# A change to a kernel

A Trainium2 kernel in raw Bass. Each change is traced through the code before it is run; then its result is given, and at the end why.

## The inputs

From the reference program:

~~~python
D_MODEL = 1024
BATCH = 1
SEQ = 256
DEPTH = 1
CHUNK = 64
MIX_WIDTH = D_MODEL
CONV_WIDTH = MIX_WIDTH // 2
CONV_KSIZE = 31
RW_WIDTH = MIX_WIDTH - CONV_WIDTH
RW_HEAD_DIM = 64
RW_HEADS = RW_WIDTH // RW_HEAD_DIM
LORA_W = 64
LORA_A = 64
LORA_G = 128
RW_PROJ = 3 * RW_WIDTH + LORA_W + LORA_A + LORA_G
IN_PROJ = 2 * CONV_WIDTH + RW_PROJ
PEER_HEADS = 8
PEER_NKEYS = 128
PEER_TOPK = 16
PEER_QDIM = 256
PEER_N_EXPERTS = PEER_NKEYS * PEER_NKEYS
PEER_TOKEN_BLOCK = 128
ALPHA = (2.0 * DEPTH) ** 0.25
BETA = (8.0 * DEPTH) ** -0.25
LN_EPS = 1e-5
GN_EPS = 64e-5
MEM_LEN = 256
HEAD_DIM = 64
EPS = 1e-6
CONV_CH = D_MODEL // 4
MOBA_WIDTH = D_MODEL // 2
N_MOBA_HEADS = MOBA_WIDTH // HEAD_DIM
GLA_WIDTH = D_MODEL // 4
N_GLA_HEADS = 4
GLA_DV = GLA_WIDTH // N_GLA_HEADS
GLA_DK = GLA_DV // 2
GLA_KEY_WIDTH = N_GLA_HEADS * GLA_DK
GLA_GATE_RANK = 16
GLA_GATE_NORMALIZER = 16.0
GLA_CHUNK = 64
MOBA_BLOCK = 256
MOBA_TOPK = 3
MOBA_QCHUNK = 32
CONV_K = 3
N_XATTN_HEADS = 4
def setup_inputs(seed=0):
    out = dict(first_inputs(seed))
    for name, value in second_inputs(seed + 1).items():
        if name != "x":
            out[name + "_2"] = value
    return out
def setup_inputs(seed=0):
    import zlib
    import numpy as np
    out = dict(_drawn_inputs(seed))
    spreads = {}
    factors = {'cond_b': 3.762,
     'conv_b': 6.8,
     'conv_ln_g': 8.0,
     'conv_ln_b': 8.0,
     'rw_w2': 8.0,
     'rw_a0': 8.0,
     'rw_kk': 8.0,
     'rw_ka': 7.241,
     'rw_rk': 3.635,
     'rw_lnx_g': 8.0,
     'rw_lnx_b': 8.0,
     'sc_conv_b_2': 6.086,
     'gla_b_gate_2': 8.0,
     'gla_norm_g_2': 3.992,
     'norm_xattn_g_2': 8.0,
     'norm_mem_g_2': 7.272,
     'ffn_conv_b_2': 23.459,
     'norm_ffn_g_2': 8.0}
    for name, (base, spread) in spreads.items():
        noise = np.random.default_rng([zlib.crc32(name.encode()), seed]).standard_normal(out[name].shape)
        drawn = base * np.exp(spread * noise) if base else spread * noise
        out[name] = __import__('jax').numpy.asarray(drawn.astype(out[name].dtype))
    for name, factor in factors.items():
        out[name] = (out[name] * factor).astype(out[name].dtype)
    return out
~~~

## The kernel

This version passes the check below. Parts that the changes do not touch are left out, as marked.

~~~python
from contextlib import ExitStack
import math
import concourse.bass as bass
from concourse import mybir
F32 = mybir.dt.float32
U32 = mybir.dt.uint32
F32R = mybir.dt.float32r
ALU = mybir.AluOpType
ACT = mybir.ActivationFunctionType
AX = mybir.AxisListType.X
P = 128
SEQ = 256
D = 1024
# ... lines 14 to 24 left out
PEER_H = 8
TOPK = 16
# ... lines 27 to 38 left out
LAST = SEQ // P * PEER_H - 1
# ... lines 40 to 116 left out
    bank_of, before = {}, {}
# ... lines 118 to 170 left out
def block_kernel(nc, A, out):
    ctx = ExitStack()
    with ctx:
        sems, counts = {}, {}
        def sem(name):
            if name not in sems:
                sems[name] = ctx.enter_context(nc.semaphore(name))
            return sems[name]
# ... lines 179 to 212 left out
        iota = sb("iota", [P, TOPK])
# ... lines 214 to 216 left out
        keep_mu = sb("keep_mu", [P, 14])
        keep_ka = sb("keep_ka", [P, 4])
        eps = sb("eps", [P, 4])
        st = sb("st", [P, 64])
        mem_kv = sb("mem_kv", [P, 4 * SEQ])
        m_k, m_v = (mem_kv[:, 2 * SEQ * i:2 * SEQ * (i + 1)].rearrange("p (a b) -> p a b", a=2) for i in range(2))
        silu_c = mem_kv[:, :].rearrange("p (k t) -> p k t", t=P)
        ARENA = 28160
        arena = sb("arena", [P, ARENA])
        arena_at = nc.sbuf_base - 4 * ARENA
        def at(off, *shape):
            v = arena[:, off:off + math.prod(shape)]
            if len(shape) == 2:
                v = v.rearrange("p (a b) -> p a b", b=shape[1])
            elif len(shape) == 3:
                v = v.rearrange("p (a b c) -> p a b c", b=shape[1], c=shape[2])
            elif len(shape) == 4:
                v = v.rearrange("p (a b c d) -> p a b c d", b=shape[1], c=shape[2], d=shape[3])
            return v
        sig_w, cum, rate_a, kk = (at(1024 * i, NPAIR, SEQ) for i in range(4))
        pairs = at(0, NHEAD, 4, P)
        rw = at(4096, 14, SEQ)
        r_, k_, v_ = rw[:, 0:4, :], rw[:, 4:8, :], rw[:, 8:12, :]
        inv, invT = at(4096, NHEAD, P), at(6144, NHEAD, P)
        gate_g = at(7680, NPAIR, SEQ)
        kr = at(8704, NPAIR, NT, 2, P)
        bd, kd = at(10752, NPAIR, SEQ), at(11776, NPAIR, SEQ)
        v_t = at(12800, NT, RW_W)
        km = at(13824, NT, NHEAD, 2, HD)
        bend_t, kend_t = at(15872, NT, RW_W), at(16896, NT, RW_W)
        T0 = 17920
        off_t = at(T0, 2, NHEAD, P)
        inv_w = at(T0 + 2048, NHEAD, P)
        wu = at(T0 + 3072, NT, 2, NHEAD, HD)
        rdw = at(T0 + 5120, NT, NPAIR, P)
        phi = at(T0 + 6144, 2, NPAIR, P)
        psi = at(T0 + 7168, 3, NPAIR, P)
        y_rw = at(26624, NPAIR, SEQ)
        state = at(T0, 2, NPAIR, P)
        u_pad = at(T0, 4, CONV_K - 1 + SEQ)
        conv = at(T0 + 1144, 4, SEQ)
        conv_t = at(T0 + 2168, 4, SEQ)
        conv_r = at(T0 + 3192, SEQ)
        taps = at(15872, 2, 2, SEQ)
        tmp = at(T0 + 3448, NPAIR, SEQ)
        grow = at(T0 + 4472, NPAIR, SEQ)
        kend, bend = at(T0 + 5496, NPAIR, SEQ), at(T0 + 6520, NPAIR, SEQ)
        raw, raw_c = at(T0 + 3448, 5, P), at(T0 + 4088, P)
        cond_b = at(27648, 512)[0:12, :]
        xn = at(12800, NT, D)
        chunk_decay = st[:, 32:48].rearrange("p (a b) -> p a b", b=NCH)
        hi_h1, lo_h1 = (parts(f"{n}_h1", arena_at + 4 * off, KD, SEQ) for n, off in (("hi", 25464), ("lo", 10752)))
        hi_in = [parts(f"hi_in_{i}", arena_at + 4 * off, KD, 2 * P) for i, off in enumerate((0, 2048, 8704))]
        ln1_g, ln1_b = at(18688, D), at(19712, D)
        h2 = at(24832, NT, D)
        y_sq, y_rs = at(8704, NPAIR, SEQ), at(9728, NPAIR, SEQ)
        gate1, shift2, scale2, gate2 = (ring[:, 0, i * D:(i + 1) * D] for i in range(4))
        keysT = ring[:, 2, 0:2 * PEER_H * P].rearrange("p (a b) -> p a b", b=P)
        q_of = ring[:, 2, 2 * PEER_H * P:2 * PEER_H * P + 4 * SEQ].rearrange("p (a b c) -> p a b c", a=2, b=2)
        memx = ring[:, 2, 0:NT * D].rearrange("p (a b) -> p a b", b=D)
        memT = ring[:, 2, NT * D:].rearrange("p (a b) -> p a b", b=SEQ)
        s12 = at(0, NT * PEER_H + 1, 2 * NKEYS)
        u_rows, v_rows = at(4352, 8, D), at(12544, 8, D)
        diag = at(20736, 2, 8, P)
        xn1, y_dve = at(0, NT, D), at(2048, D)
        ln2_g, ln2_b = (hT[:, 4 * i:4 * i + 4, :].rearrange("p a b -> p (a b)") for i in range(2))
        TK = 23808
        tk = at(TK, 2, NKEYS)
        cand = at(TK + 256, TOPK, TOPK)
        hit = at(TK + 512, 2, TOPK, TOPK)
        SM = 22784
        best = at(SM, 2, TOPK)
        best_i = at(SM + 32, 2 * TOPK).bitcast(U32).rearrange("p (a b) -> p a b", b=TOPK)
        best_f = at(SM + 64, 2, TOPK)
        sc = at(SM + 96, TOPK)
        sc_i = at(SM + 112, TOPK).bitcast(U32)
        half_i = at(SM + 128, 2 * TOPK).bitcast(U32).rearrange("p (a b) -> p a b", b=TOPK)
        half_f = at(SM + 160, 2, TOPK)
        picked = at(SM + 192, 2, TOPK)
        gate_e = at(SM + 224, TOPK)
        z = at(SM + 240, 2, 8)
        gz = at(SM + 256, 2, 8)
        aw = at(SM + 272, 2, 8)
        stage = at(SM + 864, 2 * TOPK).bitcast(U32).rearrange("p (a b) -> p a b", b=TOPK)
        experts = at(SM + 304, (NT * PEER_H + 1) * TOPK).bitcast(U32)
        gates = at(SM + 592, (NT * PEER_H + 1) * TOPK)
        cb, ch2 = at(0, 2, SEQ), at(512, 2, SEQ)
        cpad = at(1024, 2, 2 + SEQ)
        q2, k2 = at(1544, 4, SEQ), at(2568, 4, SEQ)
        v2 = at(3592, NT, 512)
        gqk, gq, gk, gv = at(4616, 2, SEQ), at(4616, SEQ), at(4872, SEQ), at(5128, NT, SEQ)
        go, glr = at(5640, 2, SEQ), at(6152, SEQ)
        sc2, pT2 = at(6408, NHEAD, 3 * P), at(9480, NHEAD, 3 * P)
        y2T = at(12552, KD, SEQ)
        lo_y2, hi_y2 = (parts(f"{n}_y2", arena_at + 4 * off, KD, SEQ) for n, off in (("lo", 12552), ("hi", 1544)))
        hi_out = [parts(f"hi_out_{i}", arena_at + 4 * off, KD, 512) for i, off in enumerate((19808, 23904))]
        G0 = 14600
        g_b, g_e, g_i, g_l = (at(G0 + 256 * i, SEQ) for i in range(4))
        qd, kdd, kend2 = (at(G0 + 1024 + 256 * i, SEQ) for i in range(3))
        kend2_t = at(G0 + 1792, NT, P)
        g_at = at(G0 + 2048, 4, NT, P)
        g_s = at(G0 + 3072, 3, SEQ)
        g_u = at(G0 + 3840, SEQ)
        g_o, g_q = at(G0 + 4096, 2, SEQ), at(G0 + 4608, 2, SEQ)
        hi_proj = parts("hi_proj", arena_at + 4 * 19808, 3, KD, 2 * P)
        hi_lr = parts("hi_lr", arena_at + 4 * 28000, KD, 16)
        xn2 = at(20480, NT, D)
        xq = at(0, 2, SEQ)
        xs, xsT = at(512, 4, 2, SEQ), at(2560, 4, 2, SEQ)
        xoT = at(4608, 2, SEQ)
        ffT = at(0, FF_PAIRS, SEQ)
        ff_u = at(5632, 4, 2, SEQ)
        hi_w = parts("hi_w", arena_at + 4 * 7680, 4, 2 * KD, P)
        hi_down = parts("hi_down", arena_at + 4 * 7680, 8, D)
        hi_ff, lo_ff = (parts(f"{n}_ff", arena_at + 4 * off, FF_PAIRS, SEQ) for n, off in (("hi", 15872), ("lo", 0)))
        hi_h = parts("hi_h", arena_at + 4 * 25952, KD, SEQ)
        top, total = at(28128, NHEAD, NT), at(28144, NHEAD, NT)
        fin_g = at(22528, D)
        fin = at(23552, NT, D)
        def down_part(kt):
            return (2 * (FF_PAIRS - 4) + kt) % 8
        def source(kind, *i):
            def cols(w, a, b):
                return w.rearrange("(k p) n -> p k n", p=P)[:, :, a:b]
            def slot_cols(s, n):
                return ring[:, s, 0:KD * n].rearrange("p (k n) -> p k n", n=n)
            if kind == "cond":
                return lambda s: [(slot_cols(s, 512), cols(A["cond_w"], 512 * i[0], 512 * i[0] + 512))]
            if kind in ("w_in", "w_in_2"):
                w = A[kind] if kind == "w_in" else A[kind][0]
                a, b = 512 * i[0], min(512 * i[0] + 512, 2816 if kind == "w_in" else 3072)
                return lambda s: [(slot_cols(s, b - a), cols(w, a, b))]
            if kind == "w_lr":
                return lambda s: [(slot_cols(s, 16), cols(A["w_in_2"][0], 3072, 3088)),
                                  (ring[0:16, s, 128:256], A["gla_w_gate_2"][0])]
            if kind == "lora":
                return lambda s: [(ring[0:64, s, 0:512], A["rw_w2"]), (ring[64:128, s, 0:512], A["rw_a2"]),
                                  (ring[:, s, 512:1024], A["rw_g2"])]
            if kind == "w_out":
                return lambda s: [(ring[:, s, :].rearrange("p (k n) -> p k n", n=D),
                                   A["w_out"].rearrange("(k p) n -> p k n", p=P)[:, 4 * i[0]:4 * i[0] + 4, :])]
            if kind == "w_out_2":
                return lambda s: [(slot_cols(s, 512), cols(A["w_out_2"][0], 512 * i[0], 512 * i[0] + 512))]
            if kind == "wq":
                return lambda s: [(slot_cols(s, 512), cols(A["peer_wq"], 512 * i[0], 512 * i[0] + 512))]
            if kind == "held":
                return lambda s: []
            if kind == "mem":
                return lambda s: [(memx, A["mem_2"][0].rearrange("(t p) d -> p t d", p=P))]
            if kind == "keys":
                return lambda s: [(ring[:, s, 1024 * e:1024 * e + 1024].rearrange("p (h d) -> p h d", d=P),
                                   A[n].rearrange("h n d -> n h d")) for e, n in enumerate(("peer_k1", "peer_k2"))]
            if kind == "wkv":
                return lambda s: [(slot_cols(s, 512), cols(A["xattn_wkv_2"][0], 0, 512))]
            if kind == "wq_2":
                return lambda s: [(slot_cols(s, 256), cols(A["xattn_wq_2"][0], 0, 256))]
            if kind == "wo_2":
                return lambda s: [(ring[:, s, 0:2 * D].rearrange("p (k n) -> p k n", n=D),
                                   A["xattn_wo_2"][0].rearrange("(k p) n -> p k n", p=P))]
            if kind == "up":
                a, b = 256 * i[0], min(256 * i[0] + 256, FF)
                return lambda s: [(ring[:, s, :].rearrange("p (k g n) -> p k g n", g=2, n=256)[:, :, g, 0:b - a],
                                   cols(A["ffn_w_up_2"][0], g * FF + a, g * FF + b)) for g in range(2)]
            if kind == "down":
                w, a, b = A["ffn_w_down_2"][0], 512 * i[0], min(512 * i[0] + 512, FF)
                n = (b - a) // P
                got = [(lambda s: (ring[:, s, 0:n * D].rearrange("p (k n) -> p k n", n=D),
# ... lines 384 to 423 left out
        def _(sp):
            for t in range(NT):
                sp.dma_start(x[:, t, :], A["x"][0, t * P:(t + 1) * P, :]).then_inc(sem(f"x_in_{t}"), 16)
# ... lines 427 to 433 left out
                    else:
                        sp.wait_ge(down_used, 4 * (last[1] + 1))
                before[s] = (name, free_after)
                if name == ("w_lr",):
                    sp.wait_ge(sem("v_in_7"), 2 * NT * PEER_H * 16)
                for dst, src in loads:
                    sp.dma_start(dst, src).then_inc(slot_in[s], 16)
            for t in range(NT):
                sp.wait_ge(sem("out_ready"), t + 1)
                sp.dma_start(out[0, t * P:(t + 1) * P, :], fin[:, t, :]).then_inc(sem("out_done"), 16)
            sp.wait_ge(sem("out_done"), 16 * NT)
        @block.gpsimd
        def _(pool):
            take_step, signal, settled = own_steps(pool, sem("pool_steps"))
            g = nc.gpsimd
            def step(ins):
                take_step(ins)
                settled()
            signal(g.memset(ones[:, :], 1.0), sem("ones_ready"))
            settled()
            step(g.memset(ident[:, :], 0.0))
            signal(g.affine_select(out=ident[:, :], in_=ident[:, :], pattern=[[-1, P]], compare_op=ALU.not_equal, fill=1.0,
                                   base=0, channel_multiplier=1), sem("ident_ready"))
            settled()
            for i, value in enumerate((LN_EPS, GN_EPS, RMS_EPS, 1.0)):
                last = g.memset(eps[:, i:i + 1], value)
                step(last) if i < 3 else signal(last, sem("eps_ready"))
            settled()
            for e in (3, 4):
                signal(g.memset(raw[:, e, :], 0.0), sem("raw_zero"))
                settled()
            step(g.memset(u_pad[:, :, 0:CONV_K - 1], 0.0))
            step(g.memset(zeros[:, :], 0.0))
            step(g.memset(mean_all[:, :], 1.0 / CONV_W))
            step(g.memset(same_head[:, :], 0.0))
            step(g.memset(mean_head[:, :], 0.0))
            for e in range(2):
                h = slice(HD * e, HD * e + HD)
                step(g.memset(same_head[h, h], 1.0))
                step(g.memset(mean_head[h, h], 1.0 / HD))
            step(g.memset(restart[:, :], 1.0))
            step(g.memset(restart[:, 0:SEQ:CHUNK], 0.0))
            for i in range(2):
                step(g.affine_select(out=earlier[:, i, :], in_=same_head[:, :], pattern=[[1, P]], compare_op=ALU.is_ge,
                                     fill=0.0, base=i - 1, channel_multiplier=-1))
            step(g.memset(level[:, :, :], 0.0))
            for i in range(6):
                b = 2 ** i
                v = level[:, i, :].rearrange("p (n e j) -> p n e j", e=2, j=b)[:, :, 1, :]
                step(g.memset(v, 1.0))
                step(g.affine_select(out=v, in_=v, pattern=[[-2 * b, P // (2 * b)], [0, b]], compare_op=ALU.is_ge, fill=0.0,
                                     base=0, channel_multiplier=1))
                step(g.affine_select(out=v, in_=v, pattern=[[2 * b, P // (2 * b)], [0, b]], compare_op=ALU.is_ge, fill=0.0,
                                     base=b - 1, channel_multiplier=-1))
            for i, back in enumerate((0, -P, 0)):
                v = alibi[:, i * P:(i + 1) * P]
                step(g.iota(v, pattern=[[1, P]], base=back, channel_multiplier=-1, allow_small_or_imprecise_dtypes=True))
                if back == 0:
                    step(g.affine_select(out=v, in_=v, pattern=[[-1, P]], compare_op=ALU.is_ge, fill=-1e30, base=0,
                                         channel_multiplier=1))
            step(g.iota(iota[:, :], pattern=[[1, TOPK]], base=0, channel_multiplier=0, allow_small_or_imprecise_dtypes=True))
            step(g.memset(gla_same[:, :], 0.0))
            for h in range(4):
                last = g.memset(gla_same[32 * h:32 * h + 32, HD * h:HD * h + HD], 1.0)
                step(last) if h < 3 else signal(last, consts_ready)
            pool.wait_ge(sem("first_tap"), 1)
            for k in range(1, CONV_K):
                pool.wait_ge(sem("tap_ready"), k)
                signal(g.tensor_tensor(conv[:, 2:4, :], conv[:, 2:4, :], taps[:, k % 2, :, :], ALU.add), sem("taps_added"))
                settled()
            pool.wait_ge(sem("y_conv_ready"), 4)
            for t in range(NT):
                pool.wait_ge(sem("pairs_ready"), t + 1)
                for i, b in enumerate((2, 4, 8, 16, 32)):
                    if i >= 2:
                        computed(pool, "inv_w", t, b // 4, 1)
                    elif t:
                        computed(pool, "inv_w", t - 1, 16 * 2 ** i, 1)
                    signal(g.tensor_tensor(off_t[:, i % 2, :, :], pairs[:, :, 0, :],
                                           level[:, i + 1, :].unsqueeze(1).to_broadcast([P, NHEAD, P]), ALU.mult),
                           sem("off_ready"))
# ... lines 515 to 541 stand in the diff
        @block.tensor
        def _(pe):
            state_of = {"n": 0}
            def early(*name):
                was_emptied(pe, *JOB_BEFORE[name])
                return bank(*name)
            def begin(*name):
                n = number[name]
                assert n == state_of["n"], (name, JOBS[state_of["n"]])
                state_of["n"] += 1
                if JOB_BEFORE[name]:
                    was_emptied(pe, *JOB_BEFORE[name])
                return bank(*name)
            def done(ins):
                ins.then_inc(mm_done, 1)
            mm = nc.tensor.matmul
            def weights(n, *name):
                return slot(*name)[:, 0:KD * n].rearrange("p (k n) -> p k n", n=n)
            def project_T(b, w, tiles, src, width=P):
                for i, f in enumerate(tiles):
                    for k in range(KD):
                        last = mm(b[0:width, i * SEQ:(i + 1) * SEQ], w[:, k, f * P:f * P + width], src[:, k, :],
                                  start=(k == 0), stop=(k == KD - 1))
                return last
            def project(b, w, src, t, n0, n1, at_col=0):
                for k in range(w.shape[1]):
                    last = mm(b[:, at_col:at_col + n1 - n0], src[:, k, t * P:(t + 1) * P], w[:, k, n0:n1],
                              start=(k == 0), stop=(k == w.shape[1] - 1))
                return last
            def transposes(b, tiles):
                for i, v in enumerate(tiles):
                    last = nc.tensor.transpose(b[0:v.shape[1], i * P:i * P + v.shape[0]], v, ident[0:v.shape[0], 0:v.shape[0]])
                return last
            pe.wait_ge(sem("ident_ready"), 1)
            pe.wait_ge(sem("c_in"), 16)
            done(nc.tensor.transpose(begin("c_T")[:, 0:KD], raw_c[0:KD, :], ident[0:KD, 0:KD]))
            def modulation(i):
                b = begin("mod", i)
                w = weights(512, "cond", i)
                mm(b, ident[0:12, i:i + 1].to_broadcast([12, P]), cond_b, start=True, stop=False)
                n = WEIGHED.get(i, 0)
                if n < KD:
                    loaded(pe, "cond", i)
                for k in range(n, KD):
                    last = mm(b, silu_c[:, k, :], w[:, k, :], start=False, stop=(n == 0 and k == KD - 1))
                if n:
                    pe.wait_ge(sem("mod_weighed"), list(WEIGHED).index(i) + 1)
                    last = mm(b, ones[:, :], w[:, 0, :], start=False, stop=True)
                done(last)
            def input_T(i):
                was_emptied(pe, "mod", i)
                pe.wait_ge(sem("h_ready"), i + 1)
                for t in range(NT):
                    b = begin("x_T", t, i)
                    done(transposes(b, [xn[:, t, (4 * i + q) * P:(4 * i + q + 1) * P] for q in range(4)]))
            was_emptied(pe, "c_T")
            pe.wait_ge(sem("cond_b_in"), 16)
            pe.wait_ge(sem("ones_ready"), 1)
            for i in (2, 0, 3):
                modulation(i)
            input_T(0)
            modulation(1)
            input_T(1)
            was_emptied(pe, "x_T", 1, 1)
            def products(out_, stationary, moving, first, last):
                (sh, sl), (mh, ml) = stationary, moving
                mm(out_, sh, mh, start=first, stop=False)
                mm(out_, sh, ml, start=False, stop=False)
                return mm(out_, sl, mh, start=False, stop=last)
            def split_in(kind, i):
                b = begin(kind, i)
                p = SPLIT_IN.index((kind, i))
                pe.wait_ge(sem("in_split"), p + 1)
                hi, lo = hi_in[p % 3], in_columns(low, kind, i)[0]
                for e in range(2):
                    f = slice(e * P, (e + 1) * P)
                    for k in range(KD):
                        last = products(b[:, e * SEQ:(e + 1) * SEQ], (hi[:, k, f], lo[:, k, f]), (hi_h1[:, k, :], lo_h1[:, k, :]),
                                        k == 0, k == KD - 1)
                done(last)
# ... lines 622 to 865 left out
            def sum_v(n, acc, between=None):
                for r in range(2):
                    first = V_ON_DVE if isinstance(n, int) and (n, r) == (LAST, 1) else 0
                    for j in range(first, 8):
                        pe.wait_ge(sem(f"v_in_{j}"), n * 32 + 16 * (r + 1))
                        if j % 4 == 0 or j == first:
                            pe.wait_ge(sem("diag_ready"), n * 4 + (2 * r + j // 4 + 1))
                        for i in range(2):
                            last = mm(acc[i], diag[:, r, j, :], v_rows[:, j, i * 512:(i + 1) * 512], start=False, stop=False)
                        last.then_inc(sem("v_free"), 1)
# ... lines 876 to 904 left out
            for t in range(NT):
# ... lines 906 to 914 left out
                with pe.Fori(2 if t == 0 else t * PEER_H + 1, PEER_H if t == 0 else LAST) as n:
                    sum_v(n, acc)
                if t:
                    sum_v(LAST, acc)
# ... lines 919 to 1089 left out
        def _(act):
# ... lines 1091 to 1109 left out
            act.dma_start(raw_c[0:KD, :], A["c"].rearrange("a (k p) -> (a k) p", p=P)).then_inc(sem("c_in"), 16)
            act.dma_start(cond_b, A["cond_b"].rearrange("(a b) -> a b", b=512)).then_inc(sem("cond_b_in"), 16)
            loads = {}
            for e, tile in enumerate(RAW_TILES):
                at_ = 0
                for name, n in tile:
                    if name == "gla_norm_g_2":
                        for q in range(2):
                            loads.setdefault(e, []).append((raw[at_:at_ + 1, e, HD * q:HD * q + HD], A[name]))
                    elif name in ("ffn_a", "ffn_g"):
                        f0, full = (0 if name == "ffn_a" else FF), FF // P
                        for q in range(4):
                            src = A["ffn_conv_b_2"][0] if q == 0 else A["ffn_conv_w_2"][0, q - 1]
# ... lines 1123 to 1126 left out
                    else:
                        flat = A[name]
# ... lines 1129 to 1269 left out
            for dst, name in ((ln1_g, "ln1_g"), (ln1_b, "ln1_b")):
                act.dma_start(dst, A[name].partition_broadcast(P)).then_inc(sem("rows_in"), 16)
# ... lines 1272 to 1301 left out
            def activate(n, between=None):
                for r in range(2):
                    act.wait_ge(sem("u_free"), n * 16 + 8 * (r + 1))
# ... lines 1305 to 1307 left out
                    if not isinstance(n, int) or n * 2 + r > 1:
                        act.wait_ge(sem("v_free"), n * 16 + 8 * (r - 1))
# ... lines 1310 to 1312 left out
                    if r == 0 and not (isinstance(n, int) and n == LAST):
# ... lines 1314 to 1341 left out
            for dst, name in ((ln2_g, "ln2_g"), (ln2_b, "ln2_b")):
                act.dma_start(dst, A[name].partition_broadcast(P)).then_inc(sem("rows2_in"), 16)
# ... lines 1344 to 1358 left out
            for t in range(NT):
# ... lines 1360 to 1363 left out
                with act.Fori(2 if t == 0 else t * PEER_H + 1, PEER_H if t == 0 else LAST) as n:
                    activate(n)
            activate(LAST)
# ... lines 1367 to 1487 left out
            act.dma_start(fin_g, A["final_norm_g_2"].partition_broadcast(P)).then_inc(sem("fin_g_in"), 16)
# ... lines 1489 to 1522 left out
        def _(dve):
# ... lines 1524 to 1798 left out
            def pick(m, done_before):
# ... lines 1800 to 1806 left out
                s(v.tensor_copy(tk.rearrange("p a b -> p (a b)"), s12[:, bass.ds(m, 1), :].rearrange("p a b -> p (a b)")))
# ... lines 1808 to 1821 left out
                s(v.tensor_tensor(cand, best[:, 0, :].unsqueeze(2).to_broadcast([P, TOPK, TOPK]),
                                  best[:, 1, :].unsqueeze(1).to_broadcast([P, TOPK, TOPK]), ALU.add))
# ... lines 1824 to 1838 left out
                s(v.tensor_scalar(half_i[:, 1, :], sc_i, TOPK - 1, None, ALU.bitwise_and))
# ... lines 1840 to 1842 left out
                s(v.tensor_tensor(hit, half_f.unsqueeze(3).to_broadcast([P, 2, TOPK, TOPK]),
                                  iota[:, :].unsqueeze(1).unsqueeze(1).to_broadcast([P, 2, TOPK, TOPK]), ALU.is_equal))
                w()
                s(v.tensor_tensor(hit, hit, best_f.unsqueeze(2).to_broadcast([P, 2, TOPK, TOPK]), ALU.mult))
# ... lines 1847 to 1849 left out
                v.scalar_tensor_tensor(out=experts[:, bass.ds(m * TOPK, TOPK)], in0=picked[:, 0, :], scalar=float(NKEYS),
                                       in1=picked[:, 1, :], op0=ALU.mult, op1=ALU.add).then_inc(sem("experts_ready"), 1)
# ... lines 1852 to 1854 left out
                s(v.tensor_scalar(gates[:, bass.ds(m * TOPK, TOPK)], gate_e, st[:, 51:52], None, ALU.mult))
                w()
                assert n[0] == HEAD_STEPS, n[0]
            def dots(n, t, between=None, after=None):
                for r in range(2):
                    for j in range(8):
                        dve.wait_ge(sem(f"u_in_{j}"), n * 32 + 16 * (r + 1))
                        ins = v.scalar_tensor_tensor(out=u_rows[:, j, :], in0=u_rows[:, j, :], scalar=1.0, in1=h2[:, t, :],
                                                     op0=ALU.mult, op1=ALU.mult, accum_out=z[:, r, j:j + 1])
                        ins.then_inc(sem("u_free"), 1)
                    dve.wait_ge(sem("gelu_ready"), n * 2 + (r + 1))
                    v.tensor_tensor(aw[:, r, :], gz[:, r, :], gates[:, bass.ds(n * TOPK + 8 * r, 8)], ALU.mult
                                    ).then_inc(sem("weights_ready"), 1)
                    if r == 0 and not (isinstance(n, int) and n == LAST):
# ... lines 1869 to 1893 left out
            with dve.Fori(PEER_H + 1, LAST) as n:
                dots(n, 1)
            dots(LAST, 1)
# ... lines 1897 to 1901 left out
            dve.wait_ge(sem("weights_ready"), 2 * LAST + 2)
            for j in range(V_ON_DVE):
                dve.wait_ge(sem(f"v_in_{j}"), LAST * 32 + 32)
                if j == 0:
                    step(v.tensor_scalar(y_dve, v_rows[:, j, :], aw[:, 1, j:j + 1], None, ALU.mult))
                else:
                    step(v.scalar_tensor_tensor(out=y_dve, in0=v_rows[:, j, :], scalar=aw[:, 1, j:j + 1], in1=y_dve, op0=ALU.mult,
# ... lines 1909 to 2115 left out
_INS = ["x", "c", "cond_w", "cond_b", "w_in", "mu_shift", "conv_w", "conv_b", "conv_ln_g", "conv_ln_b", "rw_w0", "rw_w2",
        "rw_a0", "rw_a2", "rw_g2", "rw_kk", "rw_ka", "rw_rk", "rw_lnx_g", "rw_lnx_b", "w_out", "ln1_g", "ln1_b", "peer_wq",
        "peer_k1", "peer_k2", "peer_u", "peer_v", "ln2_g", "ln2_b", "mem_2", "norm_mix_g_2", "w_in_2", "sc_conv_w_2",
# ... lines 2119 to 2135 left out
~~~

## The check

Each version is built for the chip and then run in the instruction-level simulator with its race detector on. The run must end, and the outputs must be finite and agree with the reference within bounds. A version can fail by a data race, a semaphore race, a deadlock, NaN or inf, wrong values, a read of memory that it has not written, or a refusal by the build. The simulator fills memory that was never written with NaN and refuses most reads of bytes that still belong to an earlier tile.

## Change 1, to the kernel above

~~~diff
--- before.py
+++ after.py
@@ -515,27 +515,30 @@
             def copy_rows(n):
                 pool.wait_ge(sem("experts_ready"), n + 1)
                 g.tensor_copy(stage[:, n % 2, :], experts[:, n * TOPK:(n + 1) * TOPK]).then_inc(sem("staged"), 1)
-            def gather(n):
-                pool.wait_ge(sem("staged"), n + 1)
-                for r in range(2):
-                    left = (2 * n + r - 1) * 8
-                    for j in range(8):
-                        if left >= 0:
-                            pool.wait_ge(sem("u_free"), left + j + 1)
-                        row = stage[:, n % 2, 8 * r + j:8 * r + j + 1]
-                        g.indirect_dma_start(u_rows[:, j, :], None, A["peer_u"], bass.IndirectOffsetOnAxis(ap=row, axis=0)
-                                             ).then_inc(sem(f"u_in_{j}"), 16)
-                    for j in range(8):
-                        if left >= 0:
-                            pool.wait_ge(sem("v_free"), left + j + 1)
-                        row = stage[:, n % 2, 8 * r + j:8 * r + j + 1]
-                        g.indirect_dma_start(v_rows[:, j, :], None, A["peer_v"], bass.IndirectOffsetOnAxis(ap=row, axis=0)
-                                             ).then_inc(sem(f"v_in_{j}"), 16)
-                        if (r, j) == (1, 3) and n < LAST:
-                            copy_rows(n + 1)
+            rounds = 2 * (LAST + 1)
+            def row_of(rnd, j):
+                return bass.IndirectOffsetOnAxis(ap=stage[:, rnd // 2 % 2, 8 * (rnd % 2) + j:8 * (rnd % 2) + j + 1], axis=0)
+            def gather_u(rnd, j):
+                if rnd:
+                    pool.wait_ge(sem("u_free"), (rnd - 1) * 8 + j + 1)
+                g.indirect_dma_start(u_rows[:, j, :], None, A["peer_u"], row_of(rnd, j)).then_inc(sem(f"u_in_{j}"), 16)
+            def gather_v(rnd, j):
+                if rnd:
+                    pool.wait_ge(sem("v_free"), (rnd - 1) * 8 + j + 1)
+                g.indirect_dma_start(v_rows[:, j, :], None, A["peer_v"], row_of(rnd, j)).then_inc(sem(f"v_in_{j}"), 16)
             copy_rows(0)
-            for n in range(LAST + 1):
-                gather(n)
+            pool.wait_ge(sem("staged"), 1)
+            for j in range(8):
+                gather_u(0, j)
+            for rnd in range(rounds):
+                for j in range(8):
+                    if rnd + 1 < rounds:
+                        if rnd % 2 and j == 0:
+                            pool.wait_ge(sem("staged"), (rnd + 1) // 2 + 1)
+                        gather_u(rnd + 1, j)
+                    gather_v(rnd, j)
+                    if rnd % 2 == 0 and j == 6 and rnd // 2 < LAST:
+                        copy_rows(rnd // 2 + 1)
             pool.wait_ge(sem("out2_high"), 1)
             w, dst = (m("w_out_2", 0).rearrange("p (k n) -> p k n", n=512) for m in (slot, low))
             signal(g.tensor_tensor(dst, w, hi_out[0][:, :, :], ALU.subtract), sem("out2_split_0"))
~~~

### Trace

1. The diff, in order.
- `gather(n)` is removed. It held one `staged` wait, and per round 8 `u_rows` gathers, then 8 `v_rows` gathers, with `copy_rows(n + 1)` after the v gather of (r, j) = (1, 3).
- `rounds = 2 * (LAST + 1)` is added, with `row_of(rnd, j)` indexing `stage` (slot rnd//2%2, column 8*(rnd%2)+j).
- `gather_u` and `gather_v` wait on `u_free` and `v_free`, write `u_rows[:, j]` and `v_rows[:, j]`, and increment `u_in_j` and `v_in_j`.
- The driver issues u of round 0 first, then alternates u of rnd+1 with v of rnd. `copy_rows` moves to even rounds after j = 6, and `staged` waits move to odd rounds at j = 0.

2. Indices. `LAST` = 256/128*8-1 = 15, so there are 32 rounds. Round 0 j=0 gives slot 0 column 0. Round 17 j=7 gives 8%2 = slot 0 column 15. Round 31 j=7 gives slot 1 column 15. The old `stage[:, n % 2, 8 * r + j]` names the same elements, so each gather addresses the same rows, within bounds.

3. Could `u_rows` be overwritten too early? `gather_u(rnd, j)` waits for (rnd-1)*8+j+1. Round 1 j=0 waits for 1, round 17 j=3 for 132, round 31 j=7 for 248. DVE increments `u_free` on the very instruction that reads and rewrites `u_rows[:, j, :]`, in j order. The value therefore covers that row, and the line `if rnd: pool.wait_ge(...)` closes this.

4. Could `v_rows` be overwritten too early? PE increments `v_free` on the last matmul over row j, and the Trainium skill's TensorE page states that matmuls complete in program order. Round 31 j=7 waits for 30*8+8 = 248, all from rounds 0 to 30. The rows of round 31 left to DVE by `V_ON_DVE` give no increment, and none is needed.

5. Can two transfers share `u_in_j` in flight? DVE waits for n*32+16*(r+1) before its row operation, and the next gather into j waits for that operation. The previous 16 have all arrived first. `v_in_j` has the same guard through PE. No mixed count appears.

6. Can the new order deadlock? At rnd=R, `gather_u(R+1, j)` needs dots of round R. Their u gathers were all issued in trip R-1, or in the prologue for R=0. DVE needs `gelu_ready` of R-1 first, and ACT may sit behind the diagonal work of R-2, which waits for `v_free` 8*(R-3), long since gathered. `gather_v(R, j)` needs PE on round R-1, whose v gathers were issued in trip R-1. At the last trip, rnd=31, only v gathers remain. No cycle appears in these printed waits. The lines between t=0 and t=1 are left out.

7. Does `copy_rows` block the work it needs? `copy_rows(1)` stands after v(0,6) and waits `experts_ready` >= 2. The pick calls are left out. The head branch in `dots` is taken under `r == 0`, and u of an even round is fully issued by then, so a pick placed there cannot need the u gather held behind the copy. An unseen placement is not used as a fault here.

8. Is each stage slot filled before it is read? At rnd=1 j=0 the wait is `staged` >= 2, before u(2,0) reads slot 0's neighbour; correction: u(2,0) has 2//2%2 = 1 and reads slot 1. `copy_rows(1)` filled slot 1 during rnd=0 and is the second increment. At rnd=29 j=0 the wait is >= 16, and `copy_rows(15)` ran at rnd=28. Writes precede reads through a completion semaphore.

9. Is each stage slot refilled only after its old readers finish? `copy_rows(n + 1)` writes all 16 columns. For n=1 it is called at rnd=2 after j=6 and writes slot 0, whose last reader is `gather_v(1, 7)`, column 15. The latest waits are `gather_u(3, 6)`: `u_free` >= 23, and `gather_v(2, 6)`: `v_free` >= 15. Round 1 contributes counts 9 to 16, and row 7 is count 16. Thus 15 proves v(1,0) to v(1,6) landed, but not v(1,7).

10. Does another wait cover v(1,7)? `u_free` 23 proves u of round 2 through j=6, which was issued before v(1,7). ACT's wait for round 2 is `v_free` >= 8, and for round 3 it is >= 16. `experts_ready` comes from DVE, and no printed DVE line before that pick waits for `v_in_7` of round 1. No printed chain supplies the missing count.

11. Does Pool queue order cover it? The offsets are an operand of an indirect DMA, and completion is shown by its semaphore at the full 16. The Trainium skill's GPSIMD page says consecutive Pool instructions are no barrier between Q7 cores, and that a core starts the next one when its own share is done. The tensor copy writes all partitions over its own cores. The skill does not say at which instant the offsets of an indirect DMA are consumed, so queue order is not a stated guarantee.

12. The old placement compared: for n=1, at (1, 3), Pool had waited `v_free` >= 2*8+4 = 20, which includes 16. All readers of slot 0 were complete before the overwrite. The new placement has 15. A middle trip, rnd=16 (n=8): `copy_rows(9)` writes slot 1, v(15,7) needs 128, and 127 is waited. The last, rnd=28: v(27,7) needs 224, and 223 is waited. It is one count short every time from rnd=2 on.

13. Weighing. The row buffers, counters and indices close. The exposed access is the write of `stage[:, n % 2, 15]` against the offset read of the v gather of j=7 two items earlier. A race detector that holds a DMA's operands until its completion would report it first at `copy_rows(2)`. The remaining doubt is whether the offsets count as read at issue, in which case the version would pass. The forecast is a data race on `stage`.

Verdict before the run: it fails with a data race (chance of passing: 36 in 100).

### Result

The version failed with a data race.

~~~text
RaceCondition: Single-core race (core 0)
WRITE(arena) without proper synchronization with prior op READ(arena) that updates v_in_7 to 64, but this WRITE only waited on v_in_7 >= 48.
Prior Instruction I-708 :  PL DMACopy out=[dt.float32@arena_set+19712:[[28160, 128], [1, 1024]]] in=[dt.float32@in_peer_v_set:[[1024, 16384], [1, 1024]], dt.uint32@arena_set+23679:[[28160, 128], [1, 1]], R[Pool_last_index_706]] queue=qPoolDynamic mode=Copy oob_is_err=True cce_op=AluOpType.bypass single_packet=False ant_dge_precooked=False  update:S[v_in_7]+=16
Current Instruction I-766 :  PL TensorCopy wait:S[experts_ready]>=4 out=[dt.uint32@arena_set+23664:[[28160, 128], [1, 16]]] in=[dt.uint32@arena_set+23136:[[28160, 128], [1, 16]]]  update:S[staged]++1
~~~

## Trying a fix

Steps 9 and 12 found this fault. I-708 is `gather_v(3, 7)`, whose offset at 23679 is slot 1, column 15, and which brings `v_in_7` to 64; I-766 is `copy_rows(3)` after `gather_v(4, 6)`. It holds `v_free` 31, not 32, hence `v_in_7` only 48.

~~~diff
--- before.py
+++ after.py
@@ -538,5 +538,5 @@
                         gather_u(rnd + 1, j)
                     gather_v(rnd, j)
-                    if rnd % 2 == 0 and j == 6 and rnd // 2 < LAST:
+                    if rnd % 2 == 0 and j == 7 and rnd // 2 < LAST:
                         copy_rows(rnd // 2 + 1)
             pool.wait_ge(sem("out2_high"), 1)
~~~

After `gather_v(rnd, 7)` Pool has waited for `v_free` at 8*rnd, 32 at `copy_rows(3)`, so every v gather of the old slot has landed; the u gathers are covered by `u_free`. The copy still precedes the next `staged` wait, and its `experts_ready` wait now holds back one v gather fewer, so no new deadlock arises. The remaining risk is a hidden race in left-out lines that relied on the old gather order; it looks small. Chance of passing: 82 in 100.

The patched version passed the check.

The run confirms that with the copy after `gather_v(rnd, 7)` nothing else in the change fails the check; the patched version was not run on a chip. The patch cures the fault by ordering the refill after the slot's last reader. It gives up only the issue of the copy ahead of `gather_u(rnd + 1, 7)` and `gather_v(rnd, 7)`, and the interleaving of u and v gathers stays whole. The try counted "one v gather fewer" behind the `experts_ready` wait; that wait now holds back one u gather fewer as well. The printed code has no second copy into `stage` to mend.

## Why change 1 failed

The deciding rule comes from the message: the offset read of an indirect gather counts as open until the gather's completion is waited for. Before the change each copy that refilled a slot stood four v gathers into the odd round, whose `v_free` waits had already passed the last count of the slot's old readers. The GPSIMD page of the Trainium skill says that successive Pool instructions are no barrier between cores. Harm on a chip is unsettled, and not run.

The trace in hindsight. Step 9 decided it, by finding that the last `v_free` wait is one short of row 7 of the previous round.

Step 13 is false in "would report it first at `copy_rows(2)`": the reported write is `copy_rows(3)`, at rnd=4. For rnd=2, Step 10's "No printed chain supplies the missing count" fits the printed lines, but the pick calls and the first experts are left out. The run passed `copy_rows(2)` without a report, so the pair of round 1 is ordered there, by lines that are left out. Step 12's "every time from rnd=2 on" is right as a count of Pool's own `v_free` waits, but does not by itself show a race at rnd=2.

The result settles Step 11's doubt for the checker only: the offsets are held until completion. Step 7 also rested on unseen pick placement. The completed run of the patched version shows that the simulator meets no deadlock with the copy after j = 7. With the copy after j = 6, which also holds back `gather_u(rnd + 1, 7)` and `gather_v(rnd, 7)`, the run of change 1 failed with the race, so that run does not settle the doubt.

To carry over. When gathers are reordered or an index copy is moved, take every reader of the slot being refilled, the last one above all, and compare its completion count with what the queue that writes the refill is known to have waited for at that point. A wait on another semaphore serves as well, if its increment is itself ordered after the reader's completion.
